# A change to a kernel

A Trainium2 kernel in raw Bass. Each change is traced through the code before it is run; then its result is given, and at the end why.

## The inputs

From the reference program:

~~~python
D_MODEL = 1024
BATCH = 1
SEQ = 128
DEPTH = 2
DEC_BATCH = 1
DEC_SEQ = 256
PAST_LEN = 128
GRID_W = 64
C_CONV = 256
CONV_W = 31
C_FNO = 256
FNO_GROUPS = 4
FNO_GW = C_FNO // FNO_GROUPS
N_HEADS = 8
HEAD_DIM = 64
C_RWKV = N_HEADS * HEAD_DIM
G_RANK = 128
W_RANK = 64
A_RANK = 64
N_DIR = 2
N_BRANCH = 3
D_FF = 2816
N_EXPERTS = 8
TOP_K = 2
D_FF_E = 1408
N_DENSE = (DEPTH + 1) // 2
N_MOE = DEPTH // 2
RMS_EPS = 1e-6
LN_EPS = 1e-5
GN_EPS = 64e-5
OFF_CONV = 0
OFF_FNO = OFF_CONV + 2 * C_CONV
OFF_RWKV = OFF_FNO + C_FNO
N_SHIFT = 3 * C_RWKV + G_RANK + N_DIR * (W_RANK + A_RANK)
OFF_GATE = OFF_RWKV + N_SHIFT
D_IN = OFF_GATE + N_BRANCH * D_MODEL
kernel_name = "hybrid_conv_fnet_rwkv7_diffusion_step"
~~~

The reference program's inputs, by name, type and shape:

~~~text
x_prompt: float32 [1, 128, 1024]
x_sample: float32 [1, 256, 1024]
state_rwkv: float32 [1, 2, 2, 8, 64, 64]
c: float32 [1, 1024]
c_ctx: float32 [1024]
norm1: float32 [2, 1024]
norm2: float32 [2, 1024]
w_ada: float32 [2, 1024, 6144]
b_ada: float32 [2, 6144]
w_in: float32 [2, 1024, 5760]
dw_w: float32 [2, 31, 256]
dw_b: float32 [2, 256]
conv_ln_g: float32 [2, 256]
conv_ln_b: float32 [2, 256]
w_conv_out: float32 [2, 256, 1024]
w_fno_out: float32 [2, 256, 1024]
shift_mu: float32 [2, 1920]
g_up: float32 [2, 128, 512]
dec_w0: float32 [2, 2, 512]
dec_up: float32 [2, 2, 64, 512]
iclr_a0: float32 [2, 2, 512]
iclr_up: float32 [2, 2, 64, 512]
k_k: float32 [2, 512]
k_a: float32 [2, 512]
r_k: float32 [2, 8, 64]
gn_g: float32 [2, 512]
gn_b: float32 [2, 512]
w_rwkv_out: float32 [2, 512, 1024]
w_o: float32 [2, 1024, 1024]
ffn_w_gate: float32 [1, 1024, 2816]
ffn_w_up: float32 [1, 1024, 2816]
ffn_w_down: float32 [1, 2816, 1024]
w_router: float32 [1, 1024, 8]
b_router: float32 [1, 8]
moe_w_gate: float32 [1, 8, 1024, 1408]
moe_w_up: float32 [1, 8, 1024, 1408]
moe_w_down: float32 [1, 8, 1408, 1024]
final_norm: float32 [1024]
~~~

## The kernel

This version passes the check below. Parts that the changes do not touch are left out, as marked.

~~~python
from contextlib import ExitStack
import numpy as np
import concourse.bass as bass
from concourse import mybir
P = 128
DM, DEPTH = 1024, 2
TP, TS = 128, 256
T = TP + TS
SEG = ((0, TP), (TP, T))
KD = DM // P
GRID, CONV_W = 64, 31
CC, CF, CR = 256, 256, 512
HD, NH = 64, 8
NM = CR // P
C = 64
NC_ = T // C
NCP = T // P
B = C // 2
LEVELS = 5
# ... lines 20 to 22 left out
NE, DE, KE = 8, 1408, 11
CHUNKS = ((0, 512), (512, 512), (1024, 384))
DOWN = ((0, 4), (4, 4), (8, 3))
E_PIECES = [(which, 2 * k, 2, c0, n) for c0, n in CHUNKS for which in ("moe_w_gate", "moe_w_up") for k in range(KD // 2)]
E_PIECES += [("moe_w_down", k, 1, 0, DM) for k in range(KE - 1)]
E_PIECES += [("moe_w_down", KE - 1, 1, h * DM // 2, DM // 2) for h in range(2)]
NPC = len(E_PIECES)
E_RAW, E_PARTS = NPC // 2, 4
assert NPC % E_RAW == 0 and NPC % E_PARTS == 0
CHUNK_PIECES = KD
NCODE = 3 * NE
NJOB = 16
# ... lines 35 to 43 left out
def tables():
# ... lines 45 to 57 left out
    for name, n in (("p", TP), ("s", TS)):
# ... lines 59 to 61 left out
        both = np.stack([np.cos(ang), -np.sin(ang)]) * scale
        out["time_" + name] = both.reshape(2, n // P, P, n).transpose(2, 1, 0, 3).reshape(P, -1)
    s, t = np.arange(C)[:, None], np.arange(C)[None, :]
    both = []
# ... lines 66 to 80 left out
    at, n = {}, 0
    for k, v in tables().items():
        at[k] = (n, v.shape[1])
        n += v.shape[1]
    return at, n
VEC = {
    "A": (("dw_w", 62), ("dw_b", 2), ("conv_ln_g", 2), ("conv_ln_b", 2), ("norm1", 8), ("norm2", 8)),
    "B": (("b_ada", 48), ("shift_mu", 15), ("dec_w0", 8), ("iclr_a0", 8), ("k_k", 4), ("k_a", 4),
          ("r_k", 4), ("gn_g", 4), ("gn_b", 4)),
}
# ... lines 91 to 101 stand in the diff
    n = c + 1 if d == 0 else c - 1
    if d == 0:
        return "end" if c == 1 else None if c == 5 else n
    return "end" if c == 0 else None if c == 2 else n
def L3(d):
    return 2 if d == 0 else 3
def other(d):
# ... lines 109 to 118 stand in the diff
        pe.wait_ge(s("e_pT_rest"), i * 3 + 1)
    k0, kn = DOWN[c]
    for k in range(kn):
        last = transpose(psum[6 + c % 2][:, k * P:(k + 1) * P], eprod[:, (k0 + k) * P:(k0 + k + 1) * P])
    last.then_inc(s("e_pT_full"), 1)
def e_turned(psum, parts_, c):
    k0, kn = DOWN[c]
    src = psum[6 + c % 2][:, 0:kn * P].rearrange("p (k s) -> p k s", k=kn)
    return (src,) + tuple(p[:, k0:k0 + kn, :] for p in parts_)
def e_rest(eng, s, e_raw, e_w, i, n):
# ... lines 129 to 135 stand in the diff
    with ExitStack() as ctx:
        TOTAL = 52992 - 80
        base = (nc.sbuf_base + 31) // 32 * 32
        ctx.enter_context(nc.sbuf_tensor("arena", [P, TOTAL], F32))
        psum = [ctx.enter_context(nc.psum_tensor(f"bank{i}", [P, 512], F32)) for i in range(8)]
        used = {}
        def cut(name, start, n):
            used[name] = (start, start + n)
            assert start + n <= TOTAL, (name, start + n)
            return nc.alloc_sbuf_tensor_at(name, [P, n], F32, offset=base + 4 * start, align_bytes=4)[:, :]
# ... lines 146 to 160 left out
        pc = cut("pc", o, 24).rearrange("p (m c) -> p m c", m=NM); o += 24
# ... lines 162 to 165 left out
        RING, SLOT = 6, 4 * 256
# ... lines 167 to 175 left out
        AR = cut("AR", o, 2 * NM * T).rearrange("p (m c k t) -> p m c k t", m=NM, c=NC_, k=2)
        ksq = cut("ksq", o, NM * T).rearrange("p (m t) -> p m t", m=NM)
        o += 2 * NM * T
        BK = cut("BK", o, 2 * NM * T).rearrange("p (k m t) -> p k m t", k=2, m=NM)
        Tt = cut("Tt", o, 24 * C).rearrange("p (c h w) -> p c h w", c=NCP, h=NH)
        inv = cut("inv", o + 24 * C, 24 * C).rearrange("p (c h w) -> p c h w", c=NCP, h=NH)
        U = cut("U", o + 24 * C, 24 * C).rearrange("p (c h w) -> p c h w", c=NCP, h=NH)
        yT = cut("yT", o, NM * T).rearrange("p (m t) -> p m t", m=NM)
        o += 2 * NM * T
        S1 = cut("S1", o, 24 * 256).rearrange("p (c h w) -> p c h w", c=NCP, h=NH)
# ... lines 186 to 189 left out
        tok = cut("tok", o, 2 * NCP * CR).rearrange("p (k c w) -> p k c w", k=2, c=NCP)
# ... lines 191 to 194 left out
        o += 2 * NCP * CR
        PADC = TP + 30 + 4 * (GRID + 30)
        glu = cut("glu", o, 2 * PADC).rearrange("p (m t) -> p m t", m=2)
        diag = [cut(f"diag{i}", o + 2 * PADC + i * P, P) for i in range(3)]
        assert 2 * PADC + 3 * P <= NCP * CR
        vtok = cut("vtok", o, NCP * CR).rearrange("p (c w) -> p c w", c=NCP); o += NCP * CR
        conv_b = cut("conv_b", o, 2 * T).rearrange("p (m t) -> p m t", m=2)
        diag += [cut(f"diag{3 + i}", o + 2 * T + i * P, P) for i in range(5)]
        Y = cut("Y", o, NCP * CR).rearrange("p (c w) -> p c w", c=NCP); o += NCP * CR
        St = cut("St", o, NC_ * 512).rearrange("p (c m v) -> p c m v", c=NC_, m=NM)
        o += NC_ * 512
        Sfin = cut("Sfin", o, 256).rearrange("p (m v) -> p m v", m=NM); o += 256
        XW = o
        Wb = [cut(f"Wb{i}", o + 512 * i, 512) for i in range(2)]
        Xs = [cut(f"Xs{i}", o + 512 * i, 512) for i in range(2)]
        rs = cut("rs", o, T); o += 1024
        st_in = cut("st_in", o, 1024); o += 1024
# ... lines 212 to 226 left out
        NSLOT = 3
# ... lines 228 to 239 left out
        rt_i = rt[:, 560:600].bitcast(I32)
# ... lines 241 to 244 left out
        e_raw = [cut(f"e_raw{i}", o + i * DM, DM) for i in range(E_RAW)]; o += E_RAW * DM
        e_w = [[p[:, 0, :] for p in parts(f"e_w{i}", DM, 1, o + 2 * i * DM, o + (2 * i + 1) * DM)] for i in range(E_PARTS)]
# ... lines 247 to 250 left out
        ident, ones, heads, before, iota = (tab(k) for k in ("ident", "ones", "heads", "before", "iota"))
# ... lines 252 to 276 left out
        def sem(name):
            if name not in sems:
                sems[name] = Sem(name)
            return sems[name]
        def at(name, *key):
            return sem(name).h, marks.get((name,) + key, 1)
# ... lines 283 to 285 left out
            def up(self, name, *key, by=1):
                s = sem(name)
                s.n += by
                marks[(name,) + key] = s.n
                if by == 1:
                    self.last = (s.h, s.n)
                return s.h, by
            def step(self):
                return self.up(self.steps)
            def read(self, *job):
                name = f"bank_free{marks.get(('bank',) + job, 0)}"
                self.last = at(name, *job)
                return sem(name).h, 1
            def fill(self, *job):
                return self.up(f"bank_full{marks[('bank',) + job]}", *job)
            def latest(self):
                return self.last
        def bank(*job):
            return psum[marks.get(("bank",) + job, 0)]
        def filled(*job):
            return at(f"bank_full{marks.get(('bank',) + job, 0)}", *job)
        def drained(*job):
            return at(f"bank_free{marks.get(('bank',) + job, 0)}", *job)
        blocks = []
        def cols(w, c0, n, k0=0, k=4):
# ... lines 311 to 371 left out
        def _(sp):
            S = Counts("sync_step")
            for n, (key, (src, k, w), last) in enumerate(blocks):
                if key[0] == "z" and key[2:] == (0, 0):
# ... lines 376 to 378 left out
                    for i, src_ in enumerate((dram["dec_up"][l].rearrange("d r c -> (d r) c"),
                                              dram["iclr_up"][l].rearrange("d r c -> (d r) c"), dram["g_up"][l])):
                        sp.dma_start(low[:, i, :], src_).then_inc(*S.up("low_in", l, by=16))
                if n >= RING:
                    prev = blocks[n - RING][2]
                    if blocks[n - RING][0] in last_piece:
                        sp.wait_ge(*at("rest_ready", *last_piece[blocks[n - RING][0]]))
                    elif prev[0] == "ada":
                        sp.wait_ge(*at("block_used", *prev))
                    else:
                        sp.wait_ge(*filled(*prev))
                dst = ring[n % RING][:, 0:k * w].rearrange("p (k n) -> p k n", k=k)
                sp.dma_start(dst, src).then_inc(*S.up(f"block_in{n % RING}", *key, by=16))
            sp.wait_ge(*at("h2_ready", 1))
            sp.wait_ge(*filled("o", 1, 7))
# ... lines 394 to 406 stand in the diff
            expert_weights(0, None)
            sp.wait_ge(*at("jobs_ready"))
            jobs = sp.value_load(rt_i[0:1, 0:1], min_val=NE, max_val=NJOB)
            with sp.Fori(1, jobs) as j:
                e = sp.value_load(rt_i[0:1, bass.ds(j + 1, 1)], min_val=0, max_val=NE - 1)
                expert_weights(e, j)
            sp.wait_ge(sem("out_stored").h, 16 * 7)
        @block.tensor
        def _(pe):
            E = Counts("pe_step")
            jobs = [0]
            uses = [0] * 4
            prev_job = {}
            def used_for(b, *job):
# ... lines 421 to 429 stand in the diff
                used_for(b, *job)
                return psum[b]
            def transpose(out, src, n=P):
                return pe.transpose(out, src, ident[0:n, 0:n])
            def mm(out, lhsT, rhs, start, stop):
                return pe.matmul(out, lhsT, rhs, start=start, stop=stop)
            def tile(out, w, rhs, kn=KD):
# ... lines 437 to 471 left out
            def three(out, w, x, i, k, start, stop):
                wr, wl, xr, xl = w[0][:, i], w[1][:, i], x[0][:, k], x[1][:, k]
# ... lines 474 to 476 left out
            def dense(job, phase, l, first=False):
                b = begin(*job)
                for half in range(2):
                    key = job + (half,)
# ... lines 481 to 490 left out
            def ada(l, i):
                for half in range(2):
                    w = []
                    for j in range(2):
                        key = ("ada", l, i, half, j)
# ... lines 496 to 511 left out
            for l in range(DEPTH):
# ... lines 513 to 574 left out
                for w in range(2):
# ... lines 576 to 582 left out
                    src = cvT if w == 0 else conv_b
# ... lines 584 to 586 left out
                for d in range(2):
# ... lines 588 to 592 left out
                    for cp in range(NCP):
                        for i in range(3 if d == 0 else 2):
                            b = begin("tok", l, d, cp, i)
                            for m in range(NM):
                                src = (BK[:, i, m, :] if i < 2 else z[:, 8 + m, :])[:, cp * P:(cp + 1) * P]
                                last = transpose(b[:, m * P:(m + 1) * P], src)
                            last.then_inc(*E.fill("tok", l, d, cp, i))
                    for cp in range(NCP):
                        for hp in range(NH // 2):
                            b = begin("pair", l, d, cp, hp)
                            r = slice(64 * (hp % 2), 64 * (hp % 2) + 64)
                            for i in range(2):
                                for hh in range(2):
                                    m = 2 * (hp // 2) + hh
                                    for par in range(2):
                                        q = slice(64 * par, 64 * par + 64)
                                        c = 2 * cp + par
                                        o_ = hh * 256 + i * P
# ... lines 611 to 616 stand in the diff
                            if u < NCP:
                                b = begin("X", l, d, lev, u)
                                if lev == 1:
                                    pe.wait_ge(*at("Tt_ready", l, d, 0, u))
                                else:
                                    pe.wait_ge(*drained("D", l, d, lev - 1, u))
                                for h in range(NH):
                                    for q in quads:
                                        last = mm(b[q, h * C:(h + 1) * C], S1[q, u, h, 0:C], inv[q, u, h, :], True, True)
                                last.then_inc(*E.fill("X", l, d, lev, u))
                            if u > 0:
# ... lines 628 to 631 left out
                                pe.wait_ge(*drained("X", l, d, lev, w))
                                pe.wait_ge(*at("Tt_ready", l, d, lev - 1, w))
                                for h in range(NH):
                                    for par, q in enumerate(quads):
                                        if lev < LEVELS:
                                            last = mm(b[q, h * C:(h + 1) * C], Tt[q, w, h, :], x[q, h * C:(h + 1) * C], True, True)
                                        else:
                                            to = slice(64 * par + 32 * (1 - d), 64 * par + 32 * (2 - d))
                                            fr = slice(64 * par + 32 * d, 64 * par + 32 * d + 32)
                                            last = mm(b[fr, h * B:(h + 1) * B], x[to, h * C + 32 * d:h * C + 32 * d + 32],
                                                      Tt[to, w, h, 32 * (1 - d):32 * (2 - d)], True, True)
                                last.then_inc(*E.fill(*job))
                    def meanwhile():
# ... lines 645 to 719 stand in the diff
                def gates(b_, src, kn):
                    for m in range(KD):
                        if m % 2 == 0:
                            wb = weights(("bw", l, b_, m // 2), 256, kn)
                        dense(("gate", l, b_, m), "gate", l, b_ == 0 and m == 0)
                        b = begin("br", l, b_, m)
                        tile(b[:, 0:T], lambda k: wb(k, m % 2), lambda k: src[:, k, :], kn).then_inc(*E.fill("br", l, b_, m))
                pe.wait_ge(*at("cv_ready", l))
                gates(0, cvT, 2)
                for m in range(2):
                    pe.wait_ge(*drained("fno2", l, m))
# ... lines 731 to 754 left out
                if l % 2 == 0:
# ... lines 756 to 760 left out
                    for i in range(KF):
                        pe.wait_ge(*at("prod_rest", l, i))
                        for half in range(2):
                            key = ("fd", l, i, half)
# ... lines 765 to 793 left out
            last.then_inc(*E.fill("rank"))
            pe.wait_ge(*at("jobs_ready"))
            for m in range(4):
                pe.wait_ge(*at(f"bank_free{m}", *prev_job[m]))
            pe.wait_ge(*at("fdown_done", 0))
            s = lambda name: sem(name).h
            pe.sem_inc(s("e_sc"), 6)
# ... lines 801 to 808 stand in the diff
                        cols_ = slice(k * w + c0, k * w + min(w, c0 + 512))
                        out, start, stop = k_out(k0 + k, c0)
                        out = out[:, 0:cols_.stop - cols_.start]
                        mm(out, x[0][:, k0 + k, :], wr[:, cols_], start, False)
                        mm(out, x[1][:, k0 + k, :], wr[:, cols_], False, False)
                        last = mm(out, x[0][:, k0 + k, :], wl[:, cols_], False, stop)
                last.then_inc(s("e_used"), 1)
            njobs = pe.value_load(rt_i[0:1, 0:1], min_val=NE, max_val=NJOB)
# ... lines 817 to 872 left out
        def _(act):
# ... lines 874 to 876 left out
            def rows_in(l):
                for g in (2 * l, 2 * l + 1):
                    r = 0
                    for name, n in VEC["AB"[g % 2]] + (SHARED if g == 0 else ()):
                        src = dram[name] if r >= sum(n_ for _, n_ in VEC["AB"[g % 2]]) else dram[name][l]
# ... lines 882 to 885 left out
            for j in range(3):
                src = dram["x_prompt"][0] if j == 0 else dram["x_sample"][0][(j - 1) * P:j * P, :]
# ... lines 888 to 972 left out
            for l in range(DEPTH):
# ... lines 974 to 984 left out
                for m in range(6):
                    ahead("cf", l, m)
                    act.wait_ge(*filled("cf", l, m))
                    src = bank("cf", l, m)[:, 0:T]
# ... lines 989 to 1032 left out
                for m in range(2):
                    act.wait_ge(*filled("fno2", l, m))
                    a(fnT[:, m, :], bank("fno2", l, m)[:, 0:T], ACT.Copy).then_inc(*E.read("fno2", l, m))
                act.wait_ge(*drained("cln", l, 0))
                a(conv_b, cvT, ACT.Square).then_inc(*E.up("conv_sq", l))
                act.wait_ge(*filled("cln", l, 1))
                a(conv_b[:, 0, :], bank("cln", l, 1)[:, 0:T], ACT.Sqrt, bias=eps[1e-5], scale=1.0 / CC)\
                    .then_inc(*E.read("cln", l, 1))
                act.wait_ge(*at("conv_affine", l))
                a(conv_b, cvT, ACT.Sigmoid).then_inc(*E.up("conv_sig", l))
                for d in range(2):
                    if d == 1:
                        lowrank(1)
                        exps(1)
                    for cp in range(NCP):
                        for i in range(3 if d == 0 else 2):
# ... lines 1049 to 1054 stand in the diff
                            n = 3 * lev + u
# ... lines 1056 to 1077 stand in the diff
                            a(Y[:, cp, :], bank("Y", l, d, cp)[:, :], ACT.Copy).then_inc(*E.read("Y", l, d, cp))
                    act.wait_ge(*filled("sf", l, d))
                    if (l, d) != (0, 0):
                        act.wait_ge(*at("out_stored", "state", *((l, 0) if d else (l - 1, 1))))
                    so = sout[0:64, :]
                    a(so, bank("sf", l, d)[0:64, :], ACT.Copy).then_inc(*E.read("sf", l, d))
                    act.wait_ge(*E.latest())
                    act.dma_start(new_state[0, l, d].rearrange("h v k -> v h k"), so.rearrange("p (h k) -> p h k", h=NH))\
                        .then_inc(*E.up("out_stored", "state", l, d, by=16))
                act.wait_ge(*filled("sf", l, 1))
                act.wait_ge(*filled("Y", l, 1, NCP - 1))
# ... lines 1089 to 1152 left out
            njobs = act.value_load(rt_i[0:1, 0:1], min_val=NE, max_val=NJOB)
# ... lines 1154 to 1198 left out
        def _(dve):
            E = Counts("dve_step")
            tt, ts, stt = dve.tensor_tensor, dve.tensor_scalar, dve.scalar_tensor_tensor
            M, A, SUB = ALU.mult, ALU.add, ALU.subtract
# ... lines 1203 to 1277 left out
            for l in range(DEPTH):
# ... lines 1279 to 1396 left out
                for d in range(2):
# ... lines 1398 to 1400 left out
                    for cp in range(NCP):
                        for hp in range(NH // 2):
                            dve.wait_ge(*filled("pair", l, d, cp, hp))
                            src = bank("pair", l, d, cp, hp)[:, :].rearrange("p (h w) -> p h w", h=2)
# ... lines 1405 to 1409 left out
                    for u in range(NCP):
                        dve.wait_ge(*at("Tt_eye", l, d, u))
                        dve.copy_predicated(Tt[:, u, :, :], levels(0, 1 - d), S1[:, u, :, 0:C]).then_inc(*E.step())
                        dve.wait_ge(*E.latest())
                        dve.transpose(inv[:, u, :, :], Tt[:, u, :, :]).then_inc(*E.up("Tt_ready", l, d, 0, u))
                    for lev in range(1, LEVELS):
                        for u in range(NCP):
                            dve.wait_ge(*filled("D", l, d, lev, u))
                            src = bank("D", l, d, lev, u)[:, :].rearrange("p (h w) -> p h w", h=NH)
                            dve.copy_predicated(inv[:, u, :, :], levels(lev, d), src).then_inc(*E.read("D", l, d, lev, u))
                            dve.wait_ge(*E.latest())
                            dve.transpose(Tt[:, u, :, :], inv[:, u, :, :]).then_inc(*E.up("Tt_ready", l, d, lev, u))
                    for u in range(NCP):
                        dve.wait_ge(*filled("QO", l, d, LEVELS, u))
                        for par in range(2):
                            q = slice(64 * par + 32 * d, 64 * par + 32 * d + 32)
# ... lines 1426 to 1460 stand in the diff
                            if cp == 0:
                                for i in range(NCP):
                                    dve.wait_ge(*drained('Y', l, 0, i))
                            tt(Y[:, cp, :], Y[:, cp, :], bank("Y", l, d, cp)[:, :], A).then_inc(*E.read("Y", l, d, cp))
# ... lines 1465 to 1468 left out
                def gated(b_, m):
                    dve.wait_ge(*filled("br", l, b_, m))
                    dve.wait_ge(*drained('gate', l, b_, m))
                    g = gsig(b_ * KD + m)
                    dst = merged[m] if b_ == 0 else g
                    tt(dst, g, bank("br", l, b_, m)[:, 0:T], M).then_inc(*E.read("br", l, b_, m))
# ... lines 1475 to 1617 left out
            dve.tensor_copy(rt_i[:, 17:34], jl).then_inc(*E.up("jobs_ready"))
            for k in range(6):
                dve.wait_ge(*drained('htok', k))
            s = lambda name: sem(name).h
# ... lines 1622 to 1626 left out
            njobs = dve.value_load(rt_i[0:1, 0:1], min_val=NE, max_val=NJOB)
# ... lines 1628 to 1631 left out
                    ts(sel[:, j, :], iota, slot, None, ALU.is_equal)
                    ins = ts(selc[:, j, :], iota, slot, w, ALU.is_equal, M)
                return ins
            select(dve.value_load(rt_i[0:1, 18:19], min_val=0, max_val=NCODE - 1)).then_inc(s("e_sel"), 1)
# ... lines 1636 to 1643 stand in the diff
                    tt(dst, src, rounded_.bitcast(F32), SUB).then_inc(s("e_pT_rest"), 1)
                e_rests(0, E_PARTS)
                for h in range(2):
# ... lines 1647 to 1649 left out
                done = E_PARTS
                for c, (c0, n) in enumerate(CHUNKS):
                    e_rests(done, CHUNK_PIECES * (c + 1) + E_PARTS - 1)
                    done = CHUNK_PIECES * (c + 1) + E_PARTS - 1
# ... lines 1654 to 1665 left out
                for n_ in range(6):
                    j, half = divmod(n_, 2)
# ... lines 1668 to 1670 left out
                    dst = yacc[:, j, half * 512:(half + 1) * 512]
                    tt(dst, dst, psum[6 + half][:, :], A).then_inc(s("e_sc_done"), 1)
            dve.tensor_copy(stat[:, 84:85], ident[:, 0:1]).then_inc(*E.up("yacc_ready"))
# ... lines 1674 to 1676 left out
        def _(pool):
            E = Counts("pool_step")
            def rests(*kinds):
                for n in phase_pieces(*kinds):
                    key, _, raw, _ = pieces[n]
                    pool.wait_ge(*at("rounded_ready", *key))
                    wr, wl = w_parts[n % NSLOT]
                    pool.tensor_tensor(wl, raw, wr.bitcast(F32), ALU.subtract).then_inc(*E.up("rest_ready", *key))
            for l in range(DEPTH):
                rests(("z", l), ("cf", l))
                pool.wait_ge(*filled("cf", l, 5))
                pool.memset(St, 0.0).then_inc(*E.up("St_zero", l))
                if l == 0:
                    pool.wait_ge(*drained("vec", DEPTH - 1))
                pool.wait_ge(*at("mix_done", l))
                for i in range(2 * CONV_W):
                    m, j = divmod(i, CONV_W)
                    if i >= 8 and (i - 8) % CONV_W == CONV_W - 1:
# ... lines 1695 to 1697 left out
                    pool.tensor_scalar(diag[i % 8], ident, v("dw_w", l, 2 * j + m), None, ALU.mult)\
                        .then_inc(*E.up("diag_ready", l, i))
                for d in range(2):
                    pool.wait_ge(*filled("pair", l, d, NCP - 1, NH // 2 - 1))
                    for u in range(NCP):
                        pool.tensor_copy(Tt[:, u, :, :], tab("eye64").rearrange("p (a w) -> p a w", a=1).broadcast_to([P, NH, C]))\
                            .then_inc(*E.up("Tt_eye", l, d, u))
# ... lines 1705 to 1717 stand in the diff
        "ffn_w_gate", "ffn_w_up", "ffn_w_down", "w_router", "b_router",
        "moe_w_gate", "moe_w_up", "moe_w_down", "final_norm"]
_OUTS = [(1, TP, DM), (1, TS, DM), (1, DEPTH, 2, NH, HD, HD)]
def kernel(**inputs):
# ... lines 1722 to 1726 left out
    for _ in range(2):
        nc = bacc.Bacc("TRN2", target_bir_lowering=False, num_devices=1)
        dram = {n: nc.dram_tensor(f"in_{n}", a.shape, F32, kind="ExternalInput").ap() for n, a in arrays.items()}
# ... lines 1730 to 1733 left out
~~~

## The check

Each version is built for the chip and then run in the instruction-level simulator with its race detector on. The run must end, and the outputs must be finite and agree with the reference within bounds. A version can fail by a data race, a semaphore race, a deadlock, NaN or inf, wrong values, a read of memory that it has not written, or a refusal by the build. The simulator fills memory that was never written with NaN and refuses most reads of bytes that still belong to an earlier tile.

## Change 1, to the kernel above

~~~diff
--- before.py
+++ after.py
@@ -91,11 +91,10 @@
 SHARED = (("final_norm", 8), ("c", 8), ("c_ctx", 8))
 R_LG, R_MX, R_IX, R_IF, R_D, R_P, R_OH = 24, 48, 72, 96, 120, 124, 132
 R_CW, R_RK, R_CNT, R_SL, R_FL, R_PS, R_JL, R_TM = 180, 252, 276, 284, 356, 372, 388, 408
-def order(d):
-    return (0, 2, 1, 3, 4, 5) if d == 0 else (1, 5, 0, 4, 3, 2)
 def steps(d):
-    c = order(d)
-    return (((0, c[0]), (1, c[1])), ((2, c[2]), (3, c[3])), ((4, c[4]),), ((5, c[5]),))
+    return ((2,), (0, 3), (1, 4), (5,)) if d == 0 else ((5,), (1, 4), (0, 3), (2,))
+def u_slot(c):
+    return 0 if c in (2, 5) else 1 if c % 3 == 0 else 2
 def starts(d):
     return (0, 2) if d == 0 else (1, 5)
 def nxt(d, c):
@@ -109,10 +108,6 @@
     return 5 - L3(d)
 def flat(ap):
     return ap if len(ap.shape) == 1 else ap.rearrange("a b -> (a b)")
-def e_rester(n):
-    name = "pool" if n % 3 == 2 else "dve"
-    return f"e_rest_{name}", sum((m % 3 == 2) == (name == "pool") for m in range(n))
-E_EACH = {name: sum(e_rester(n)[0] == name for n in range(NPC)) for name in ("e_rest_pool", "e_rest_dve")}
 def e_transposes(pe, s, transpose, psum, eprod, i, c):
     pe.wait_ge(s("e_prod"), i * 3 + 3 + c + 1)
     if c == 2:
@@ -129,7 +124,7 @@
     _, _, kn, _, w = E_PIECES[n]
     eng.wait_ge(s("e_rounded"), i * NPC + n + 1)
     wr, wl = (p[:, 0:kn * w] for p in e_w[n % E_PARTS])
-    eng.tensor_tensor(wl, e_raw[n % E_RAW][:, 0:kn * w], wr.bitcast(F32), ALU.subtract).then_inc(s(e_rester(n)[0]), 1)
+    eng.tensor_tensor(wl, e_raw[n % E_RAW][:, 0:kn * w], wr.bitcast(F32), ALU.subtract).then_inc(s("e_rest"), 1)
 def build(nc, dram, outs, marks):
     yp, ys, new_state = outs
     tcol, ncols = table_columns()
@@ -394,13 +389,12 @@
             sp.wait_ge(*at("out_stored", "state", 1, 1))
             def expert_weights(e, job):
                 for n, (name, k0, kn, c0, w) in enumerate(E_PIECES):
-                    by, before_ = e_rester((n - E_RAW) % NPC)
                     if n >= E_RAW and job is None:
-                        sp.wait_ge(sem(by).h, before_ + 1)
+                        sp.wait_ge(sem("e_rest").h, n - E_RAW + 1)
                     elif n >= E_RAW:
-                        sp.wait_ge(sem(by).h, job * E_EACH[by] + before_ + 1)
+                        sp.wait_ge(sem("e_rest").h, job * NPC + n - E_RAW + 1)
                     elif job is not None:
-                        sp.wait_ge(sem(by).h, (job - 1) * E_EACH[by] + before_ + 1)
+                        sp.wait_ge(sem("e_rest").h, (job - 1) * NPC + n - E_RAW + NPC + 1)
                     src = dram[name][0, e].rearrange("(k p) n -> p k n", p=P)[:, k0:k0 + kn, c0:c0 + w]
                     dst = e_raw[n % E_RAW][:, 0:kn * w].rearrange("p (k n) -> p k n", k=kn)
                     sp.dma_start(dst, src).then_inc(sem(f"e_in{n % E_RAW}").h, 16)
@@ -421,9 +415,9 @@
                 uses[b] += 1
                 marks[(f"bank_free{b}",) + job] = uses[b]
                 prev_job[b] = job
-            def begin(*job):
-                b = jobs[0] % 4
-                jobs[0] += 1
+            def begin(*job, use=None):
+                b = jobs[0] % 4 if use is None else use
+                jobs[0] += use is None
                 marks[("bank",) + job] = b
                 if b in prev_job:
                     pe.wait_ge(*at(f"bank_free{b}", *prev_job[b]))
@@ -611,6 +605,13 @@
                                         last = mm(b[q, o_:o_ + P], BK[r, i, m, c * C:(c + 1) * C],
                                                   AR[r, m, c, :, :], True, True)
                             last.then_inc(*E.fill("pair", l, d, cp, hp))
+                    if d == 0:
+                        pe.wait_ge(*at("st_in", l))
+                    b = begin("s0", l, d)
+                    sti = st_in.rearrange("p (d h k) -> p d h k", d=2, h=NH)
+                    for m in range(NM):
+                        last = transpose(b[:, m * C:(m + 1) * C], sti[0:64, d, 2 * m:2 * m + 2, :], 64)
+                    last.then_inc(*E.fill("s0", l, d))
                     quads = [slice(64 * par, 64 * par + 64) for par in range(2)]
                     for lev in range(1, LEVELS + 1):
                         for u in range(NCP + 1):
@@ -645,75 +646,90 @@
                         if next(next_ada, None) is None:
                             for _ in range(FILL):
                                 mm(psum[7][:, 0:P], ident, ident, True, True)
-                    if d == 0:
-                        pe.wait_ge(*at("st_in", l))
-                    b = begin("s0", l, d)
-                    sti = st_in.rearrange("p (d h k) -> p d h k", d=2, h=NH)
-                    for m in range(NM):
-                        last = transpose(b[:, m * C:(m + 1) * C], sti[0:64, d, 2 * m:2 * m + 2, :], 64)
-                    last.then_inc(*E.fill("s0", l, d))
-                    for step in steps(d):
-                        for n, c in step:
-                            cp, par = divmod(c, 2)
-                            q = slice(64 * par, 64 * par + 64)
-                            b = begin("W", l, d, c)
-                            for h in range(NH):
-                                mm(b[q, h * C:(h + 1) * C], S1[q, cp, h, 2 * C:3 * C], vtok[q, cp, h * C:(h + 1) * C],
-                                   h == 0, False)
-                            if c == starts(d)[1]:
-                                pe.wait_ge(*drained("s0", l, d))
-                            else:
-                                pe.wait_ge(*at("S_ready", l, d, c))
+                    def chunk(c):
+                        return c // 2, slice(64 * (c % 2), 64 * (c % 2) + 64)
+                    def w_values(i):
+                        b = begin("W", l, d, i, use=i % 2)
+                        for h in range(NH):
+                            for c in steps(d)[i]:
+                                cp, q = chunk(c)
+                                last = mm(b[q, h * C:(h + 1) * C], S1[q, cp, h, 2 * C:3 * C], vtok[q, cp, h * C:(h + 1) * C],
+                                          h == 0, c == starts(d)[0] and h == NH - 1)
+                        return last
+                    w_values(0)
+                    for i, step in enumerate(steps(d)):
+                        b = bank("W", l, d, i)
+                        if i == 0:
+                            pe.wait_ge(*drained("s0", l, d))
+                        else:
+                            for c in steps(d)[i - 1]:
+                                if nxt(d, c) != "end":
+                                    pe.wait_ge(*drained("S", l, d, c))
+                        for m in range(NM):
+                            for c in step:
+                                if c != starts(d)[0]:
+                                    last = mm(b[chunk(c)[1], m * P:(m + 1) * P], AR[:, m, c, 0, :], St[:, c, m, :], False, m == NM - 1)
+                        last.then_inc(*E.fill("W", l, d, i))
+                        if i + 1 < len(steps(d)):
+                            w_values(i + 1)
+                        else:
+                            meanwhile()
+                        b = begin("U", l, d, i, use=i % 2)
+                        pe.wait_ge(*drained("W", l, d, i))
+                        if i == 0:
+                            for u in range(NCP):
+                                pe.wait_ge(*drained("QO", l, d, LEVELS, u))
+                        for h in range(NH):
+                            for c in step:
+                                cp, q = chunk(c)
+                                last = mm(b[q, h * C:(h + 1) * C], Tt[q, cp, h, :], Wb[i % 2][q, h * C:(h + 1) * C], True, True)
+                        last.then_inc(*E.fill("U", l, d, i))
+                        if nxt(d, step[-1]) is None:
+                            continue
+                        into = [begin("S", l, d, c, use=2 + j) for j, c in enumerate(step)]
+                        for j, c in enumerate(step):
+                            if c != starts(d)[0]:
+                                for half in range(2):
+                                    mm(into[j][:, 0:256], ident, St[:, c, :, half * C:(half + 1) * C], half == 0, False)
+                        def into_state(k, values, start):
                             for m in range(NM):
-                                last = mm(b[q, m * P:(m + 1) * P], AR[:, m, c, 0, :], St[:, c, m, :], False, m == NM - 1)
-                            last.then_inc(*E.fill("W", l, d, c))
+                                for hh in range(2):
+                                    for j, c in enumerate(step):
+                                        cp, q = chunk(c)
+                                        hr = hh ^ (c % 2)
+                                        h, r = 2 * m + hr, slice(64 * hr, 64 * hr + 64)
+                                        last = mm(into[j][r, m * C:(m + 1) * C], tok[q, k, cp, h * C:(h + 1) * C], values(q, c, h),
+                                                  start and c == starts(d)[0] and m == 0, not start and m == NM - 1)
+                                        if not start and m == NM - 1 and hh == 1:
+                                            last.then_inc(*E.fill("S", l, d, c))
+                        into_state(1, lambda q, c, h: vtok[q, c // 2, h * C:(h + 1) * C], True)
+                        pe.wait_ge(*drained("U", l, d, i))
+                        into_state(0, lambda q, c, h: U[q, u_slot(c), h, :], False)
                         meanwhile()
-                        for n, c in step:
-                            cp, par = divmod(c, 2)
-                            q = slice(64 * par, 64 * par + 64)
-                            b = begin("U", l, d, c)
-                            pe.wait_ge(*drained("W", l, d, c))
-                            if n == 0:
-                                for u in range(NCP):
-                                    pe.wait_ge(*drained("QO", l, d, LEVELS, u))
-                            for h in range(NH):
-                                last = mm(b[q, h * C:(h + 1) * C], Tt[q, cp, h, :], Wb[n % 2][q, h * C:(h + 1) * C], True, True)
-                            last.then_inc(*E.fill("U", l, d, c))
-                        meanwhile()
-                        for n, c in step:
-                            if nxt(d, c) is None:
-                                continue
-                            cp, par = divmod(c, 2)
-                            q = slice(64 * par, 64 * par + 64)
-                            b = begin("S", l, d, c)
-                            pe.wait_ge(*drained("U", l, d, c))
-                            for h in range(NH):
-                                m, r = h // 2, slice(64 * (h % 2), 64 * (h % 2) + 64)
-                                oc = b[r, m * C:(m + 1) * C]
-                                hs = slice(h * C, (h + 1) * C)
-                                mm(oc, tok[q, 1, cp, hs], vtok[q, cp, hs], True, False)
-                                last = mm(oc, tok[q, 0, cp, hs], U[q, cp, h, :], False, True)
-                            last.then_inc(*E.fill("S", l, d, c))
                         meanwhile()
                     if d == 1:
                         for _ in next_ada:
                             pass
-                    pe.wait_ge(*drained("U", l, d, order(d)[-1]))
+                    pe.wait_ge(*drained("U", l, d, len(steps(d)) - 1))
                     for cp in range(NCP):
                         b = begin("Y", l, d, cp)
-                        halves_ = [(slice(64 * par, 64 * par + 64), 2 * cp + par) for par in range(2)]
-                        for m in range(NM):
-                            for q, c in halves_:
-                                mm(b[q, m * P:(m + 1) * P], AR[:, m, c, 1, :], St[:, c, m, :], m == 0, False)
+                        pair = (2 * cp, 2 * cp + 1)
                         for h in range(NH):
                             hs = slice(h * C, (h + 1) * C)
-                            for q, c in halves_:
-                                mm(b[q, hs], S1[q, cp, h, C:2 * C], U[q, cp, h, :], False, False)
-                            for q, c in halves_:
-                                last = mm(b[q, hs], S1[q, cp, h, 3 * C:4 * C], vtok[q, cp, hs], False, h == NH - 1)
+                            for c in pair:
+                                q = chunk(c)[1]
+                                mm(b[q, hs], S1[q, cp, h, 3 * C:4 * C], vtok[q, cp, hs], h == 0, False)
+                            for c in pair:
+                                q = chunk(c)[1]
+                                last = mm(b[q, hs], S1[q, cp, h, C:2 * C], U[q, u_slot(c), h, :], False,
+                                          c == starts(d)[0] and h == NH - 1)
+                        for m in range(NM):
+                            for c in pair:
+                                if c != starts(d)[0]:
+                                    last = mm(b[chunk(c)[1], m * P:(m + 1) * P], AR[:, m, c, 1, :], St[:, c, m, :], False, m == NM - 1)
                         last.then_inc(*E.fill("Y", l, d, cp))
                     b = begin("sf", l, d)
-                    pe.wait_ge(*at("Sfin_ready", l, d))
+                    pe.wait_ge(*drained("S", l, d, 1 - d))
                     for m in range(NM):
                         last = transpose(b[0:64, m * P:(m + 1) * P], Sfin[:, m, :])
                     last.then_inc(*E.fill("sf", l, d))
@@ -801,8 +817,7 @@
             pe.sem_inc(s("e_used"), E_PARTS)
             def e_piece(i, n, x, k_out):
                 _, k0, kn, _, w = E_PIECES[n]
-                by, before_ = e_rester(n)
-                pe.wait_ge(s(by), i * E_EACH[by] + before_ + 1)
+                pe.wait_ge(s("e_rest"), i * NPC + n + 1)
                 wr, wl = e_w[n % E_PARTS]
                 for k in range(kn):
                     for c0 in range(0, w, 512):
@@ -1049,6 +1064,12 @@
                             act.wait_ge(*filled("tok", l, d, cp, i))
                             dst = tok[:, i, cp, :] if i < 2 else vtok[:, cp, :]
                             a(dst, bank("tok", l, d, cp, i)[:, :], ACT.Copy).then_inc(*E.read("tok", l, d, cp, i))
+                    act.wait_ge(*filled("s0", l, d))
+                    act.wait_ge(*at("St_zero", l))
+                    for hh in range(2):
+                        r = slice(64 * hh, 64 * hh + 64)
+                        ins = a(St[r, starts(d)[1], :, r], bank("s0", l, d)[r, 0:256].rearrange("p (m v) -> p m v", m=NM), ACT.Copy)
+                    ins.then_inc(*E.read("s0", l, d))
                     for lev in range(1, LEVELS + 1):
                         for u in range(NCP):
                             act.wait_ge(*filled("X", l, d, lev, u))
@@ -1056,22 +1077,15 @@
                             if n >= 5:
                                 act.wait_ge(*filled("D", l, d, *divmod(n - 2, 3)))
                             a(Xs[n % 2], bank("X", l, d, lev, u)[:, :], ACT.Copy).then_inc(*E.read("X", l, d, lev, u))
-                    act.wait_ge(*filled("s0", l, d))
-                    act.wait_ge(*filled("QO", l, d, LEVELS, NCP - 1))
-                    act.wait_ge(*at("St_zero", l))
-                    c0 = starts(d)[1]
-                    for hh in range(2):
-                        r = slice(64 * hh, 64 * hh + 64)
-                        ins = a(St[r, c0, :, r], bank("s0", l, d)[r, 0:256].rearrange("p (m v) -> p m v", m=NM), ACT.Copy)
-                    ins.then_inc(*E.read("s0", l, d))
                     if d == 1 and l + 1 < DEPTH:
                         load_state(l + 1)
-                    for n, c in enumerate(order(d)):
-                        q = slice(64 * (c % 2), 64 * (c % 2) + 64)
-                        act.wait_ge(*filled("W", l, d, c))
-                        if n >= 2:
-                            act.wait_ge(*filled("U", l, d, order(d)[n - 2]))
-                        a(Wb[n % 2][q, :], bank("W", l, d, c)[q, :], ACT.Copy).then_inc(*E.read("W", l, d, c))
+                    act.wait_ge(*filled("QO", l, d, LEVELS, NCP - 1))
+                    for i, step in enumerate(steps(d)):
+                        q = slice(64 * (step[0] % 2), 64 * (step[0] % 2) + 64) if len(step) == 1 else slice(0, P)
+                        act.wait_ge(*filled("W", l, d, i))
+                        if i >= 2:
+                            act.wait_ge(*filled("U", l, d, i - 2))
+                        a(Wb[i % 2][q, :], bank("W", l, d, i)[q, :], ACT.Copy).then_inc(*E.read("W", l, d, i))
                     if d == 0:
                         for cp in range(NCP):
                             act.wait_ge(*filled("Y", l, d, cp))
@@ -1426,35 +1440,24 @@
                             ins = dve.tensor_copy(Tt[q, u, :, 32 * (1 - d):32 * (2 - d)],
                                                   bank("QO", l, d, LEVELS, u)[q, 0:256].rearrange("p (h w) -> p h w", h=NH))
                         ins.then_inc(*E.read("QO", l, d, LEVELS, u))
-                    c0 = starts(d)[0]
-                    dve.wait_ge(*at("St_zero", l))
-                    dve.memset(St[:, c0, :, :], 0.0).then_inc(*E.up("S_ready", l, d, c0))
-                    for step in steps(d):
-                        for _, c in step:
-                            cp, par = divmod(c, 2)
-                            q = slice(64 * par, 64 * par + 64)
-                            dve.wait_ge(*filled("U", l, d, c))
-                            dve.tensor_copy(U[q, cp, :, :], bank("U", l, d, c)[q, :].rearrange("p (h v) -> p h v", h=NH))\
-                                .then_inc(*E.read("U", l, d, c))
-                        for _, c in step:
+                    for i, step in enumerate(steps(d)):
+                        q = slice(64 * (step[0] % 2), 64 * (step[0] % 2) + 64) if len(step) == 1 else slice(0, P)
+                        dve.wait_ge(*filled("U", l, d, i))
+                        dve.tensor_copy(U[q, u_slot(step[0]), :, :], bank("U", l, d, i)[q, :].rearrange("p (h v) -> p h v", h=NH))\
+                            .then_inc(*E.read("U", l, d, i))
+                        for c in sorted(step, key=lambda c: nxt(d, c) == "end"):
                             n = nxt(d, c)
                             if n is None:
                                 continue
                             dve.wait_ge(*filled("S", l, d, c))
-                            dst = lambda r: Sfin[r, :, :] if n == "end" else St[r, n, :, r]
                             if n == "end" and (l, d) != (0, 0):
                                 dve.wait_ge(*filled("sf", *((l, 0) if d else (l - 1, 1))))
-                            for r in (slice(0, 64), slice(64, P)):
-                                ins = tt(dst(r), bank("S", l, d, c)[r, 0:256].rearrange("p (m v) -> p m v", m=NM),
-                                         St[r, c, :, r], A)
-                            ins.then_inc(*E.read("S", l, d, c))
-                            dve.wait_ge(*E.latest())
-                            for r in (slice(0, 64), slice(64, P)):
-                                ins = tt(dst(r), dst(r), pc[r, :, c:c + 1].broadcast_to([64, NM, HD]), M)
-                            if n == "end":
-                                ins.then_inc(*E.up("Sfin_ready", l, d))
-                            else:
-                                ins.then_inc(*E.up("S_ready", l, d, n))
+                            for hh in range(2):
+                                r = slice(64 * hh, 64 * hh + 64)
+                                dst = Sfin[r, :, :] if n == "end" else St[r, n, :, r]
+                                ins = tt(dst, bank("S", l, d, c)[r, 0:256].rearrange("p (m v) -> p m v", m=NM),
+                                         pc[r, :, c:c + 1].broadcast_to([64, NM, HD]), M)
+                                ins.then_inc(*(E.read("S", l, d, c) if hh else E.step()))
                     if d == 1:
                         for cp in range(NCP):
                             dve.wait_ge(*filled("Y", l, d, cp))
@@ -1636,8 +1639,7 @@
             with dve.Fori(0, njobs) as i:
                 def e_rests(n0, n1):
                     for n in range(n0, n1):
-                        if e_rester(n)[0] == "e_rest_dve":
-                            e_rest(dve, s, e_raw, e_w, i, n)
+                        e_rest(dve, s, e_raw, e_w, i, n)
                 def e_turn_rest(c):
                     dve.wait_ge(s("e_pT"), i * 3 + c + 1)
                     src, rounded_, dst = e_turned(psum, eprodT, c)
@@ -1705,13 +1707,6 @@
                 rests(("gate", l), ("o", l))
                 if l % 2 == 0:
                     rests(("fg", l), ("fu", l), ("fd", l))
-            s = lambda name: sem(name).h
-            pool.wait_ge(*at("jobs_ready"))
-            njobs = pool.value_load(rt_i[0:1, 0:1], min_val=NE, max_val=NJOB)
-            with pool.Fori(0, njobs) as i:
-                for n in range(NPC):
-                    if e_rester(n)[0] == "e_rest_pool":
-                        e_rest(pool, s, e_raw, e_w, i, n)
 _INS = ["x_prompt", "x_sample", "state_rwkv", "c", "c_ctx", "norm1", "norm2", "w_ada", "b_ada", "w_in",
         "dw_w", "dw_b", "conv_ln_g", "conv_ln_b", "w_conv_out", "w_fno_out", "shift_mu", "g_up",
         "dec_w0", "dec_up", "iclr_a0", "iclr_up", "k_k", "k_a", "r_k", "gn_g", "gn_b", "w_rwkv_out", "w_o",
~~~

### Trace

1. Hunks in order.
 - `order` goes; `steps(d)` now gives chunk tuples; `u_slot` is new.
 - `e_rester` and `E_EACH` go; `e_rest` increments a single semaphore `e_rest`, and SP waits on it.
 - `begin` takes `use=`.
 - PE: `s0` moves ahead of the level loop, and the W/U/S/Y/sf section is rewritten over banks 0 to 3, `St`, `U`, `Wb`, `Sfin`. `e_piece` waits on `e_rest`.
 - ACT: the `s0` copy moves up, and W copies go per step.
 - DVE: the `St` memset goes, U copies go per step, and the state update becomes one multiply. now does all expert rests.
 - Pool: its expert loop goes.

2. Chunk chains. `nxt(0,·)` gives 0→1→end and 2→3→4→5→None. `steps(0)` = (2),(0,3),(1,4),(5), so each predecessor is in an earlier step. `nxt(1,·)` gives 5→4→3→2→None and 1→0→end; `steps(1)` = (5),(1,4),(0,3),(2) agrees. Each two-chunk step has one even and one odd chunk, so the halves q are disjoint. The test `nxt(d, step[-1]) is None` looks at 2,3,4,5 for d=0 and 5,4,3,2 for d=1; only the last step continues.

3. U slots. Chunks 2 and 5 share slot 0 with parities 0 and 1; 0 and 3 share slot 1; 1 and 4 share slot 2. The copy at `u_slot(step[0])` covers both halves for pairs and only q for singles. All six half-slots are written once per direction. `U` aliases `inv`: could the first U copy overwrite an `inv` still being read? It waits `filled("U", l, d, 0)`, issued on PE after the last X matmul, and the Trainium skill's TensorE page states that MATMULs complete in program order. Closed.

4. Is the removed memset needed? It zeroed `St[:, starts(d)[0]]`, chunk 0 or 1. W, the identity copy and Y all skip that chunk by `c != starts(d)[0]`, so no stale state is consumed. In d=1, chunk 1 still holds d=0 data but is not read; chunk 0 receives new diagonal blocks from S(1). Off-diagonal blocks stay zero because writes go only to `St[r, n, :, r]`.

5. The DVE wait on `St_zero` left with the memset. Are DVE writes to `St` still after the Pool memset? ACT waits `St_zero` before the `s0` copy; PE waits `drained("s0")` before W(0); DVE's first `St` write waits `filled("S", l, d, 2)`. The chain is transitive. The PE reads of `St` follow the same wait.

6. The early `s0` copy for d=1 writes chunk 5, which the d=0 Y matmuls read. ACT waits `filled("s0", l, 1)`, issued after them on PE. The earlier DVE write of chunk 5, from S(4), was waited for by PE before W(3). Its old QO wait guarded the `Xs`/`Wb` alias, and that wait still stands directly before the W copies, the first writes to `Wb`. `load_state(l + 1)` overwrites `st_in` only after `filled("s0", l, 1)`.

7. Bank ownership for d=0. W0 takes bank 0, W1 bank 1, then U0 bank 0 after `drained W0`. S(2) takes bank 2. At i=1, W2 begins in bank 0, whose previous job is U0, already drained before the S matmuls that read `U`. U1 takes bank 1; S(0), S(3) take banks 2, 3. At i=2, W3 begins in bank 1 after U1; U2 takes bank 0; S(1), S(4) take banks 2, 3 after S(0), S(3) drained. At i=3, U3 takes bank 1. Each `begin` waits the previous owner's `bank_free`, so `uses[b]` matches the increments one by one and no two consumers race on a count. Rotation resumes for Y with the same waits.

8. W(i+1) stays open across `meanwhile()`. Would an ada job needing bank (i+1)%2 deadlock? The ada body is left out. The printed lines show it apart from bank jobs: SP waits `block_used` for it instead of `filled`, and the filler uses `psum[7]`. Nothing printed puts it in banks 0 to 3; this remains some risk.

9. Accumulation flags. W: h=0 starts each q half, later heads find clear bits and overwrite, then `AR`·`St` adds. S for a carried chunk: identity with half 0 starts all four quadrants over columns 0:256, and half 1 adds. Since off-diagonal blocks are zero, row half r receives exactly `St[r, c, :, r]`. For the start chunk, m=0 with k=1 starts once for hh=0 and once for hh=1, on different r halves; neither clears the other. The last matmul at m=3, hh=1 fills. Y starts once per half at h=0 on the `vtok` product; the U and `St` products then add.

10. Row tiles. Does one bank and quadrant meet different row tiles at once in `into_state`? For (0,3): bank 2 gets only rows 0:64, bank 3 only rows 64:128; the hr swap changes output halves only. Full-height identity and `AR` matmuls against half-height ones in a bank exist in W before the change as well, but that alone proves little; they are not two row tiles of one tiling mode, which is the case the Trainium skill's PSUM page reports as a collision.

11. DVE update. Old: (S+St)·pc. New: PSUM now holds S+St and is multiplied by `pc`: the same value. One operand is PSUM, one SBUF, legal. `E.read` sits on hh=1, after hh=0 on the FIFO. `Sfin`: sf waits `drained("S", l, d, 1 - d)`, c=1 for d=0 and c=0 for d=1, the chunks whose `nxt` is "end". DVE takes the "end" chunk second, and its `filled("sf", ...)` was issued in the previous direction. No cycle.

12. Wb. ACT at i=2 overwrites `Wb[0]` after `filled U(0)`; at i=3 after U(1). Single steps copy and read only q. W(i) on PE waits the needed S of step i-1: S(2); S(0), S(3); S(4). The d=1 case gives S(5); S(1), S(4); S(3).

13. Expert rests. NPC = 24+10+2 = 36, E_RAW = 18. SP job 0, n=18 waits 1; job 1, n=0 waits 19, which is rest of piece 18, the last user of raw slot 0; job 1, n=18 waits 37. DVE increments in piece order, and PE waits i·36+n+1. DVE blocking: chunk 0 covers pieces to 10; piece 10's part slot needs piece 6 used, within PE's first eight. Chunk 2 reaches piece 26, needing 22, still a gate/up piece. The later down ranges are left out; piece 35 was Pool's, so that the range ends at 36 is unseen.

14. Weighing. No fault is met in the printed lines. The riskiest new access is the open W(i+1) bank together with the `St` identity accumulation; it closes by `begin`'s `bank_free` wait and the `drained("S", ...)` and `drained("s0", ...)` waits. The residual doubt is the unseen ada banks and the unseen end of the rest ranges. The forecast is that the version passes.

Verdict before the run: it passes the check (chance of passing: 82 in 100).

### Result

The version passed the check. It also gave the right result on a Trainium2 chip.

## Why change 1 passed

A near version failed with a data race:

~~~text
PsumBankConflict: PSUM bank conflict (core 0): PE WRITE(bank2) and the earlier PE WRITE(bank2) both use PSUM bank 2, partitions 0-31, and nothing orders them: the earlier instruction is PE instruction #1719 and engine PE is only synchronized with PE instructions through #1678. PSUM collision: two Tensor Engine matmuls from different row tiles (stationary operands at SBUF partitions 0 and 64, tiling mode 64x64) write the same PSUM bank quadrant (partitions 0-63 and 0-63) without ordering. The PE array runs different row tiles of one tiling mode concurrently; on trn2 this is NRT error 1004 (PSUM_COLLISION) at 4 or more fp32 columns per matmul and silently wrong sums at 1-2 columns.
[cut]
~~~

From that version to this one (the hunks that bear on the fault; 3 others are left out):

~~~diff
--- before.py
+++ after.py
@@ -197,5 +197,5 @@
         diag += [cut(f"diag{3 + i}", o + 2 * T + i * P, P) for i in range(5)]
         Y = cut("Y", o, NCP * CR).rearrange("p (c w) -> p c w", c=NCP); o += NCP * CR
-        St = cut("St", o, NC_ * 256).rearrange("p (c m v) -> p c m v", c=NC_, m=NM)
+        St = cut("St", o, NC_ * 512).rearrange("p (c m v) -> p c m v", c=NC_, m=NM)
         o += NC_ * 512
         Sfin = cut("Sfin", o, 256).rearrange("p (m v) -> p m v", m=NM); o += 256
@@ -416,7 +416,7 @@
                 marks[(f"bank_free{b}",) + job] = uses[b]
                 prev_job[b] = job
-            def begin(*job):
-                b = jobs[0] % 4
-                jobs[0] += 1
+            def begin(*job, use=None):
+                b = jobs[0] % 4 if use is None else use
+                jobs[0] += use is None
                 marks[("bank",) + job] = b
                 if b in prev_job:
@@ -649,9 +649,6 @@
                     def chunk(c):
                         return c // 2, slice(64 * (c % 2), 64 * (c % 2) + 64)
-                    def head_halves(m, c):
-                        for hh in (c % 2, 1 - c % 2):
-                            yield 2 * m + hh, slice(64 * hh, 64 * hh + 64)
                     def w_values(i):
-                        b = begin("W", l, d, i)
+                        b = begin("W", l, d, i, use=i % 2)
                         for h in range(NH):
                             for c in steps(d)[i]:
@@ -663,11 +660,14 @@
                     for i, step in enumerate(steps(d)):
                         b = bank("W", l, d, i)
-                        pe.wait_ge(*(at("S_ready", l, d, i - 1) if i else drained("s0", l, d)))
+                        if i == 0:
+                            pe.wait_ge(*drained("s0", l, d))
+                        else:
+                            for c in steps(d)[i - 1]:
+                                if nxt(d, c) != "end":
+                                    pe.wait_ge(*drained("S", l, d, c))
                         for m in range(NM):
-                            for (ha, ra), (hb, rb) in zip(head_halves(m, step[0]), head_halves(m, step[-1])):
-                                for c, h, r in ((step[0], ha, ra), (step[-1], hb, rb))[:len(step)]:
-                                    if c != starts(d)[0]:
-                                        last = mm(b[chunk(c)[1], h * C:(h + 1) * C], AR[r, m, c, 0, :], St[r, c, m, :],
-                                                  False, m == NM - 1)
+                            for c in step:
+                                if c != starts(d)[0]:
+                                    last = mm(b[chunk(c)[1], m * P:(m + 1) * P], AR[:, m, c, 0, :], St[:, c, m, :], False, m == NM - 1)
                         last.then_inc(*E.fill("W", l, d, i))
                         if i + 1 < len(steps(d)):
@@ -687,16 +687,24 @@
                         if nxt(d, step[-1]) is None:
                             continue
-                        b = begin("S", l, d, i)
-                        def into_state(k, values, start, stop):
+                        into = [begin("S", l, d, c, use=2 + j) for j, c in enumerate(step)]
+                        for j, c in enumerate(step):
+                            if c != starts(d)[0]:
+                                for half in range(2):
+                                    mm(into[j][:, 0:256], ident, St[:, c, :, half * C:(half + 1) * C], half == 0, False)
+                        def into_state(k, values, start):
                             for m in range(NM):
-                                for (ha, ra), (hb, rb) in zip(head_halves(m, step[0]), head_halves(m, step[-1])):
-                                    for j, (c, h, r) in enumerate(((step[0], ha, ra), (step[-1], hb, rb))[:len(step)]):
+                                for hh in range(2):
+                                    for j, c in enumerate(step):
                                         cp, q = chunk(c)
-                                        last = mm(b[r, j * 256 + m * C:j * 256 + (m + 1) * C], tok[q, k, cp, h * C:(h + 1) * C],
-                                                  values(q, c, h), start and m == 0 and j == 0, stop)
-                            return last
-                        into_state(1, lambda q, c, h: vtok[q, c // 2, h * C:(h + 1) * C], True, False)
+                                        hr = hh ^ (c % 2)
+                                        h, r = 2 * m + hr, slice(64 * hr, 64 * hr + 64)
+                                        last = mm(into[j][r, m * C:(m + 1) * C], tok[q, k, cp, h * C:(h + 1) * C], values(q, c, h),
+                                                  start and c == starts(d)[0] and m == 0, not start and m == NM - 1)
+                                        if not start and m == NM - 1 and hh == 1:
+                                            last.then_inc(*E.fill("S", l, d, c))
+                        into_state(1, lambda q, c, h: vtok[q, c // 2, h * C:(h + 1) * C], True)
                         pe.wait_ge(*drained("U", l, d, i))
-                        into_state(0, lambda q, c, h: U[q, u_slot(c), h, :], False, True).then_inc(*E.fill("S", l, d, i))
+                        into_state(0, lambda q, c, h: U[q, u_slot(c), h, :], False)
+                        meanwhile()
                         meanwhile()
                     if d == 1:
@@ -717,12 +725,10 @@
                                           c == starts(d)[0] and h == NH - 1)
                         for m in range(NM):
-                            for heads_ in zip(head_halves(m, pair[0]), head_halves(m, pair[1])):
-                                for c, (h, r) in zip(pair, heads_):
-                                    if c != starts(d)[0]:
-                                        last = mm(b[chunk(c)[1], h * C:(h + 1) * C], AR[r, m, c, 1, :], St[r, c, m, :],
-                                                  False, m == NM - 1)
+                            for c in pair:
+                                if c != starts(d)[0]:
+                                    last = mm(b[chunk(c)[1], m * P:(m + 1) * P], AR[:, m, c, 1, :], St[:, c, m, :], False, m == NM - 1)
                         last.then_inc(*E.fill("Y", l, d, cp))
                     b = begin("sf", l, d)
-                    pe.wait_ge(*at("Sfin_ready", l, d))
+                    pe.wait_ge(*drained("S", l, d, 1 - d))
                     for m in range(NM):
                         last = transpose(b[0:64, m * P:(m + 1) * P], Sfin[:, m, :])
@@ -1060,6 +1066,9 @@
                             a(dst, bank("tok", l, d, cp, i)[:, :], ACT.Copy).then_inc(*E.read("tok", l, d, cp, i))
                     act.wait_ge(*filled("s0", l, d))
-                    a(St[:, starts(d)[1], :, :], bank("s0", l, d)[:, 0:256].rearrange("p (m v) -> p m v", m=NM), ACT.Copy)\
-                        .then_inc(*E.read("s0", l, d))
+                    act.wait_ge(*at("St_zero", l))
+                    for hh in range(2):
+                        r = slice(64 * hh, 64 * hh + 64)
+                        ins = a(St[r, starts(d)[1], :, r], bank("s0", l, d)[r, 0:256].rearrange("p (m v) -> p m v", m=NM), ACT.Copy)
+                    ins.then_inc(*E.read("s0", l, d))
                     for lev in range(1, LEVELS + 1):
                         for u in range(NCP):
@@ -1698,4 +1688,5 @@
                 rests(("z", l), ("cf", l))
                 pool.wait_ge(*filled("cf", l, 5))
+                pool.memset(St, 0.0).then_inc(*E.up("St_zero", l))
                 if l == 0:
                     pool.wait_ge(*drained("vec", DEPTH - 1))
~~~

The change could most easily have broken in how PE shares a PSUM bank. The near version used 64-row operands `AR[r, m, c, 0, :]`, with `r` taking both halves while `b[chunk(c)[1], ...]` stayed fixed. It also put both chunks of a step in one S bank: at `m=0`, chunk 0 writes `r` 0:64 from stationary partitions 0, then chunk 3 writes `r` 0:64 from partitions 64. Y repeated the W form.

The message reports stationary operands at partitions 0 and 64, both writing bank 2, partitions 0-63, in mode 64x64, unordered. It does not name the job, but W comes before S and Y, and its first step fits: the `AR` matmul with `r` 0:64, then the one with `r` 64:128, into one half of the bank.

The rule is in the message and the skill's PSUM page: different row tiles of one tiling mode must not write one bank quadrant unordered.

Here W and Y use full-height `AR[:, m, c, ...]` with `St[:, c, m, :]`, and S takes a bank per chunk, `into = [begin("S", l, d, c, use=2 + j) ...]`. All half-height writers of one S bank then share `tok[q, ...]`, one row tile. Full height is numerically right because `pool.memset(St, 0.0)` and writes to `St[r, ..., r]` only leave the off-diagonal blocks zero. Bank reuse passes through the wait in `begin`.

The trace in hindsight. Step 10 decided the S part: in `into_state`, bank 2 only from rows 0:64, bank 3 only from rows 64:128 for (0,3). Steps 4 and 9 supply the zero blocks, and step 7 the bank handover.

Step 10 is false in one phrase: "Full-height identity and AR matmuls against half-height ones in a bank exist in W before the change". Only the `AR` ones did; the `ident` matmuls into the S banks are new.

Step 14 ranked the open W bank and the identity accumulation as riskiest, not the row tiles that broke the near version.

Step 8 (ada banks) and the end of the rest ranges in step 13 rested on left-out lines; the pass shows neither stops this version. The chip run also gave the right result.

To carry over. When matmuls are cut to 64 rows or two chunks are packed into one bank, list for each bank quadrant the stationary operands' start partitions, and check that two row tiles of one tiling mode never write it without a wait that covers the earlier matmul, or an explicit drain, between them.
